# A change to a kernel

A Trainium2 kernel in Tile for eight cores. Each change is traced through the code before it is run; then its result is given, and at the end why.

## The inputs

From the reference program:

~~~python
D_MODEL = 2048
BATCH = 1
SEQ = 256
DEPTH = 2
N_MIXERS = 2
N_HEADS = 16
HEAD_DIM = D_MODEL // N_HEADS
DSA_KV_HEADS = 4
DSA_GROUP = N_HEADS // DSA_KV_HEADS
IDX_HEADS = 16
IDX_DIM = 128
TOPK_MAX = 256
Q_BLOCK = 128
D_FF = 5632
CONV_WIDTH = 3
ROPE_THETA = 10000.0
NORM_EPS = 1e-6
N_A_LAYERS = (DEPTH + 1) // 2
N_B_LAYERS = DEPTH // 2
DSA_Q_COLS = N_HEADS * HEAD_DIM
DSA_KV_COLS = DSA_KV_HEADS * HEAD_DIM
DSA_QI_COLS = IDX_HEADS * IDX_DIM
DSA_KI_COLS = IDX_DIM
DSA_WI_COLS = IDX_HEADS
DSA_IN_COLS = DSA_Q_COLS + 2 * DSA_KV_COLS + DSA_QI_COLS + DSA_KI_COLS + DSA_WI_COLS
kernel_name = "hybrid_stickbreaking_dsa_convffn"
_drawn_inputs = setup_float32
def setup_float32(seed: int = 0) -> dict:
    key = jax.random.key(0)
    ks = jax.random.split(key, 16)
    f32 = jnp.float32
    def nrm(k, shape, fan_in):
        return jax.random.normal(k, shape, f32) * (fan_in ** -0.5)
    def gain(k, shape):
        return 1.0 + 0.02 * jax.random.normal(k, shape, f32)
    return {
        "x": jax.random.normal(ks[0], (BATCH, SEQ, D_MODEL), f32),
        "attn_norm_g": gain(ks[1], (DEPTH, D_MODEL)),
        "ffn_norm_g": gain(ks[2], (DEPTH, D_MODEL)),
        "sb_w_qkv": nrm(ks[3], (N_A_LAYERS, D_MODEL, 3 * N_HEADS * HEAD_DIM), D_MODEL),
        "sb_w_o": nrm(ks[4], (N_A_LAYERS, N_HEADS * HEAD_DIM, D_MODEL), N_HEADS * HEAD_DIM),
        "dsa_w_in": nrm(ks[5], (N_B_LAYERS, D_MODEL, DSA_IN_COLS), D_MODEL),
        "dsa_q_norm_g": gain(ks[6], (N_B_LAYERS, HEAD_DIM)),
        "dsa_k_norm_g": gain(ks[7], (N_B_LAYERS, HEAD_DIM)),
        "dsa_ik_norm_g": gain(ks[8], (N_B_LAYERS, IDX_DIM)),
        "dsa_w_o": nrm(ks[9], (N_B_LAYERS, N_HEADS * HEAD_DIM, D_MODEL), N_HEADS * HEAD_DIM),
        "ffn_w_up": nrm(ks[10], (DEPTH, D_MODEL, 2 * D_FF), D_MODEL),
        "ffn_conv_w": nrm(ks[11], (DEPTH, CONV_WIDTH, 2 * D_FF), CONV_WIDTH),
        "ffn_conv_b": 0.01 * jax.random.normal(ks[12], (DEPTH, 2 * D_FF), f32),
        "ffn_w_down": nrm(ks[13], (DEPTH, D_FF, D_MODEL), D_FF),
    }
def setup_float32(seed=0):
    import zlib
    import numpy as np
    out = dict(_drawn_inputs(seed))
    spreads = {}
    factors = {'dsa_q_norm_g': 8.0, 'dsa_k_norm_g': 8.0, 'dsa_ik_norm_g': 3.512, 'ffn_conv_b': 3.808}
    for name, (base, spread) in spreads.items():
        noise = np.random.default_rng([zlib.crc32(name.encode()), seed]).standard_normal(out[name].shape)
        drawn = base * np.exp(spread * noise) if base else spread * noise
        out[name] = __import__('jax').numpy.asarray(drawn.astype(out[name].dtype))
    for name, factor in factors.items():
        out[name] = (out[name] * factor).astype(out[name].dtype)
    return out
def setup_inputs():
    return {k: jnp.asarray(v).astype(jnp.bfloat16) for k, v in setup_float32(0).items()}
~~~

## The kernel

This version passes the check below. Parts that the changes do not touch are left out, as marked.

~~~python
import math
import numpy as np
import concourse.bass as bass
from concourse import mybir
F32 = mybir.dt.float32
BF = mybir.dt.bfloat16
FP = mybir.dt.float16
ALU = mybir.AluOpType
ACT = mybir.ActivationFunctionType
AX = mybir.AxisListType
G = [list(range(8))]
AGB = 4
K1 = 5
EPS = 1e-6
NEG = -1.0e30
SC = 1.0 / math.sqrt(128.0)
def input_shard_spec():
    eight = ("core_a", "core_b", "hbm")
    return {
        "sb_w_o": (None, None, eight),
        "dsa_w_o": (None, None, eight),
        "ffn_w_down": (None, None, eight),
    }
# ... lines 24 to 37 left out
def kernel(tc, ins, outs):
# ... lines 39 to 46 left out
    with es:
# ... lines 48 to 52 left out
        def bank(name):
            return pp.tile([128, 512], F32, name=name, tag="mm", bufs=5)
        def small(name, dt=F32):
            return pp.tile([128, 2048 // mybir.dt.size(dt)], dt, name=name, tag="sm", bufs=3)
        wz = ap_.tile([128, 128], BF, name="wz", tag="dg", bufs=2)
        nc.gpsimd.memset(wz[:], 0.0)
        wps = bank("warm")
        def warm(n):
            for _ in range(n):
                nc.tensor.matmul(wps[:, 0:128], wz[:], wz[:], start=True, stop=True)
        warm(24)
        x_d = ins["x"][0]
        xt = [ap_.tile([128, 2048], BF, name=f"xt{t}", tag="four", bufs=2) for t in range(2)]
        gst = cp.tile([25, 128], BF, name="gst")
        cst = cp.tile([128, 8 * 128 + 256], F32, name="cst")
        idb = cp.tile([128, 128], BF, name="idb")
        wqkv_d = ins["sb_w_qkv"][0]
        wbig = wp.tile([128, 16, 768], BF, name="wqkv", tag="win", bufs=1)
        def lqkv(j, eng, k0=0, k1=16):
            eng.dma_start(
                out=wbig[:, k0:k1, j * 256 : (j + 1) * 256],
                in_=wqkv_d[k0 * 128 : k1 * 128, bass.ds(pid * 256 + j * 2048, 256)].rearrange("(k p) c -> p k c", p=128),
            )
# ... lines 76 to 87 left out
        xo_t = ap_.tile([128, 2, 256], BF, name="xo_t", tag="k1", bufs=K1)
        nc.sync.dma_start(out=xo_t[:], in_=x_d[:, bass.ds(pid * 256, 256)].rearrange("(b p) f -> p b f", p=128))
        def load_wo(name, eng):
            w = wp.tile([128, 16, 256], BF, name=name, tag="wo", bufs=1)
            eng.dma_start(out=w[:], in_=ins[name][0].rearrange("(k p) c -> p k c", p=128))
            return w
# ... lines 94 to 100 left out
        cstg = ap_.tile([11, 8, 128], BF, name="cstg", tag="t2", bufs=4)
# ... lines 102 to 121 left out
        def load_up(l):
            w = wp.tile([128, 16, 1408], BF, name=f"up{l}", tag="up", bufs=1)
            u_d = ins["ffn_w_up"][l]
            eng, p_ = (nc.scalar, pida) if l == 0 else (nc.sync, pid)
            def part(d0, half, c0, n, k0=0, k1=16):
                off = p_ * 704 + half * 5632 + c0
                eng.dma_start(
                    out=w[:, k0:k1, d0 : d0 + n],
                    in_=u_d[k0 * 128 : k1 * 128, bass.ds(off, n)].rearrange("(k p) c -> p k c", p=128),
                )
            def chunk(c, half):
                if half == 0:
                    part(c * 352, 0, c * 352, 352)
                elif c == 0:
                    part(768, 1, 0, 352)
                else:
                    part(1120, 1, 352, 288)
                    part(704, 1, 640, 64)
# ... lines 140 to 153 left out
        def gate_on(eng, cell, fn):
            (eng.copy if eng is nc.scalar else eng.tensor_copy)(cell, epst[0:1, :])
            fn()
        def load_down(l):
            eng = nc.scalar if l == 0 else nc.sync
            d = ins["ffn_w_down"][l].rearrange("(r q) c -> r q c", q=704)
            w = wp.tile([128, 8, 5, 256], BF, name=f"dn{l}", tag="dn", bufs=1)
            m = wp.tile([128, 8, 256], BF, name=f"dnm{l}", tag="dnm", bufs=1)
            def chunk(c):
                if c < 4:
                    for r in (2 * c, 2 * c + 1):
                        eng.dma_start(out=w[:, r], in_=d[r, 0:640, :].rearrange("(i p) c -> p i c", p=128))
                else:
                    for u in range(2):
                        eng.dma_start(out=m[u * 64 : u * 64 + 64], in_=d[:, 640:704, :].rearrange("r p c -> p r c"))
# ... lines 169 to 177 left out
        epst = cp.tile([128, 1], F32, name="epst")
        nc.gpsimd.memset(epst[:], EPS)
        mine = cp.tile([128, 8], F32, name="mine")
        nc.sync.dma_start(out=mine[:], in_=own_d[bass.ds(pid, 1), :].to_broadcast([128, 8]))
        lneps = cp.tile([128, 1], F32, name="lneps")
        nc.gpsimd.memset(lneps[:], math.log(EPS))
        idh = cp.tile([128, 128], FP, name="idh")
        gp = cp.tile([128, 25], F32, name="gp")
# ... lines 186 to 188 left out
        def at(shape, dt, name, tag, bufs):
            return ap_.tile(shape, dt, name=name, tag=tag, bufs=bufs)
        turn = [0]
        def stream():
            turn[0] += 1
            return turn[0] % 3
        def exchange(dst, src, prep, ns=4200):
            with tc.collective(replica_groups=G, shared_outs=[dst], sems=1, stream=stream()) as cc:
                (recv,) = cc.sems
                prep()
                inc = cc.remote_dma_broadcast_einops(dst, src, remote_sem=recv, repeat="R p f -> S p R f")
                cc.wait_inc(recv, inc, acquire=[dst], expected_ns=ns)
        class Several:
            def __init__(self, dsts):
                self.dsts, self.n, self.inc = dsts, 0, 0
            def __enter__(self):
                self.cm = tc.collective(replica_groups=G, shared_outs=self.dsts, sems=len(self.dsts), stream=stream())
                self.cc = self.cm.__enter__()
                return self
            def __exit__(self, *a):
                return self.cm.__exit__(*a)
            def send(self, src, ns=3500, part=None, last=True):
                dst, sem = self.dsts[self.n], self.cc.sems[self.n]
                self.inc += self.cc.remote_dma_broadcast_einops(
                    dst if part is None else part, src, remote_sem=sem, repeat="R p f -> S p R f"
                )
                if last:
                    self.cc.wait_inc(sem, self.inc, acquire=[dst], expected_ns=ns)
                    self.n, self.inc = self.n + 1, 0
        def mms(ps, pairs, start=True, stop=True):
            n = len(pairs)
            for i, (l, r) in enumerate(pairs):
                nc.tensor.matmul(ps, l, r, start=start and i == 0, stop=stop and i == n - 1)
        def split(dst_hi, dst_lo, src):
            nc.scalar.copy(dst_hi, src)
            nc.vector.tensor_tensor(dst_lo, src, dst_hi, ALU.subtract)
        def rstd_diag(rs, name, act=False):
            dg = at([128, 128], F32, f"dg_{name}", "dg", 2)
            if act:
                nc.scalar.activation(dg[:], ident, ACT.Copy, scale=rs)
            else:
                nc.vector.tensor_scalar(dg[:], ident, rs, None, ALU.mult)
            return dg
        def bcast_rstd(rs, name, act=False, dg=None):
            if dg is None:
                dg = rstd_diag(rs, name, act)
            ps = small(f"bcp_{name}")
            nc.tensor.matmul(ps[:, 0:128], ones, dg[:], start=True, stop=True)
            bc = at([128, 128], F32, f"bc_{name}", "bc", 3)
            (nc.scalar.copy if act else nc.vector.tensor_copy)(bc[:], ps[:, 0:128])
            return bc
        def rstd_col(ss, name):
            rs = at([128, 1], F32, f"rs_{name}", "rs", 4)
            nc.scalar.activation(rs[:], ss, ACT.Ln, bias=epst[:], scale=1.0 / 2048.0)
            nc.scalar.activation(rs[:], rs[:], ACT.Exp, scale=-0.5)
            return rs
        def go(g, n=1):
            for _ in range(n):
                next(g)
        def fin(g):
            for _ in g:
                pass
# ... lines 251 to 254 left out
        def enter_t(tb, q):
            if (tb, q) == (0, 3):
                ps = pp.tile([128, 1024], BF, name="xtp03", tag="mm", bufs=5)
            else:
                ps = small(f"xtp{tb}{q}", BF)
            xps[tb, q] = ps
            for i in range(4):
                k = q * 4 + i
                nc.tensor.transpose(ps[:, i * 128 : (i + 1) * 128], xt[tb][:, k * 128 : (k + 1) * 128], idb[:])
        def enter_e(tb, q):
            if h0[tb] is None:
                h0[tb] = at([128, 2, 16, 128], FP, f"h0_{tb}", "ag", AGB)
            h, ps = h0[tb], xps.pop((tb, q))
            for i in range(4):
                k = q * 4 + i
                nc.scalar.activation(h[:, 0, k, :], ps[:, i * 128 : (i + 1) * 128], ACT.Copy, scale=gp[:, k : k + 1])
            for i in range(4):
                k = q * 4 + i
                nc.vector.scalar_tensor_tensor(
                    h[:, 1, k, :], ps[:, i * 128 : (i + 1) * 128], gp[:, k : k + 1], h[:, 0, k, :], ALU.mult, ALU.subtract
                )
        def enter_s(tb):
            ss = at([128, 1], F32, f"ss0_{tb}", "ss", 2)
            junk = at([128, 2048], BF, f"junk{tb}", "ag", AGB)
            nc.scalar.activation(junk[:], xt[tb][:], ACT.Square, accum_out=ss[:])
            rc0[tb] = rstd_col(ss[:], f"l0{tb}")
        def enter_bc(tb):
            bc0[tb] = bcast_rstd(rc0[tb][:], f"l0{tb}")
        gsw = cp.tile([128, 3], F32, name="gsw")
        tabc = cp.tile([128, 2, 2, 2, 128], FP, name="tabc")
        tabi = cp.tile([128, 2, 2, 128], F32, name="tabi")
        cvp = cp.tile([128, 8, 12], F32, name="cvp")
# ... lines 287 to 343 left out
        def v0(tb):
            h = h0[tb]
            psv = bank(f"vps{tb}")
            mms(psv[:, 0:256], [(h[:, pr, k, :], wbig[:, k, 512:768]) for pr, k in rhs0])
            v = at([128, 2, 256], FP, f"v{tb}", "v0", 2)
            nc.scalar.activation(v[:, 0, :], psv[:, 0:256], ACT.Copy, scale=rc0[tb][:])
            nc.vector.scalar_tensor_tensor(v[:, 1, :], psv[:, 0:256], rc0[tb][:], v[:, 0, :], ALU.mult, ALU.subtract)
            vv[tb] = v
        O = [None, None]
        def attn0(tb):
            nst = tb + 1
            W = nst * 128
            def t2(name):
                return at([128, 2, 256], F32, f"{name}{tb}", "t2", 4)
# ... lines 358 to 408 left out
        def wo(tb, w, npr, name):
            ps = [bank(f"wo_{name}{f}") for f in range(2)]
            for f in range(2):
                mms(
                    ps[f][:, 0:128],
                    [(w[:, k, f * 128 : f * 128 + 128], O[tb](k, pr)) for k in range(16) for pr in range(npr)],
                )
            return [p[:, 0:128] for p in ps]
        def wo_half(tb, w, name, f, parts):
            ps = bank(f"wo_{name}{f}")
            mms(ps[:, 0:128], [(w[:, k, f * 128 : f * 128 + 128], O[tb](k, 0)) for k in range(16)])
            parts.append(ps[:, 0:128])
        def send_x2(parts, gcol, tb, name, pair, mid0, mid1=None):
# ... lines 422 to 453 left out
            def acc(k, pr):
                f = k % 2
                o = (k // 2) * (n + 2 * f) + pr * 128
                return e16[f][:, o : o + 128]
            R = {"acc": acc, "two": True}
            def recv():
                ss = at([128, 1], F32, f"ss_{name}", "ss", 2)
                s8 = at([128, 8], F32, f"s8_{name}", "m8", 2)
                nc.scalar.activation(s8[:], evs[1][:, :, n // 2], ACT.Copy, accum_out=ss[:])
                R["rs"] = rstd_col(ss[:], name)
                R["dg"] = rstd_diag(R["rs"][:], name, True)
            def recv_bc():
                R["bc"] = bcast_rstd(R["rs"][:], name, True, R["dg"])
            R["recv"], R["recv_bc"] = recv, recv_bc
            return R
        def send_x(parts, gcol, tb, name, pair, mid=None, act=False):
# ... lines 470 to 493 left out
            def acc(k, pr):
                o = (k // 2) * st_ + pr * 256 + (k % 2) * 128
                return e16[:, o : o + 128]
            R = {"acc": acc}
            def recv():
                ss = at([128, 1], F32, f"ss_{name}", "ss", 2)
                if act:
                    s8 = at([128, 8], F32, f"s8_{name}", "m8", 2)
                    nc.scalar.activation(s8[:], ev[:, :, nf // 2], ACT.Copy, accum_out=ss[:])
                else:
                    nc.vector.tensor_reduce(ss[:], ev[:, :, nf // 2], AX.X, ALU.add)
                R["rs"] = rstd_col(ss[:], name)
            def recv_bc():
                R["bc"] = bcast_rstd(R["rs"][:], name, act)
            R["recv"], R["recv_bc"] = recv, recv_bc
            return R
        halos = [cp.tile([128, 11, 2], F32, name="halo0")]
        halo1 = cp.tile([128, 11, 2], FP, name="halo1")
        HB = {0: 0, 1: 1, 5: 2, 6: 3, 2: 4, 3: 5, 7: 6, 8: 7, 10: 8, 4: 9, 9: 10}
        ncb = cp.tile([128, 11], F32, name="ncb")
        PIECES = [((0, 1), (5, 2), (3, 4)), ((0, 1), (2, 3), (5, 4))]
# ... lines 515 to 520 left out
            def lhs(k, j):
                if j == 10:
                    return ws[:, k, 640:768]
                o = (j // 5) * 768 + (j % 5) * 128
                return ws[:, k, o : o + 128]
            def slot(i):
                if i == 5 or i == 2:
                    return 1, int(i == 2)
                return (0 if i < 2 else 2), (i in (1, 4)) * npr
            def piece(i):
                pi, s0 = slot(i)
                if pi not in src:
                    src[pi] = at([128, 4, 128], FP, f"pc{l}{tb}{pi}", "pc", 2)
                return src[pi], s0
            def at_unit(q, fn):
                later.setdefault(q, []).append(fn)
# ... lines 537 to 554 left out
            def stage2(q, j, ut, c, w):
                nc.vector.scalar_tensor_tensor(c[:], ut[:, 1:129], w(1), c[:], ALU.mult, ALU.add)
                nc.vector.scalar_tensor_tensor(c[:], ut[:, 0:128], w(0), c[:], ALU.mult, ALU.add)
                if j < 5:
                    gate(j, c[:], 128)
                elif j < 10:
                    glu(q, j - 5, cv[j][:], 128)
                else:
                    gate(5, c[0:64, :], 64)
                    vs = at([64, 128], F32, f"vs{l}{tb}", "lo", 1)
                    nc.scalar.copy(vs[:], c[64:128, :])
                    at_unit(q + 2, lambda: glu(q + 1, 5, vs[:], 64))
            def gate(i, g, np_):
                s = at([128, 128], F32, f"s{l}{tb}{i}", "sl", 3)
                se = s[0:np_, :]
                nc.scalar.activation(se, g, ACT.Exp, scale=-1.0)
                nc.scalar.activation(se, se, ACT.Ln, bias=1.0)
                nc.scalar.activation(se, se, ACT.Exp, scale=-1.0)
                sg[i] = (s, g)
            def glu(q, i, v, np_):
                s, g = sg.pop(i)
                se = s[0:np_, :]
                p, s0 = piece(i)
                nc.vector.tensor_tensor(se, se, g, ALU.mult)
                if npr == 1 and np_ == 128:
                    nc.vector.tensor_tensor(p[:, s0, :], se, v, ALU.mult)
                else:
                    nc.vector.tensor_tensor(se, se, v, ALU.mult)
                    nc.scalar.copy(p[0:np_, s0, :], se)
                    at_unit(q + 2, lambda: low_part(i, s, p, s0, np_))
                if i in (1, 2):
                    at_unit(q + 2, lambda: gather(i - 1, lambda: None))
            def low_part(i, s, p, s0, np_):
                if np_ == 128:
                    nc.vector.tensor_tensor(p[:, s0 + 1, :], s[:], p[:, s0, :], ALU.subtract)
                else:
                    nc.vector.tensor_tensor(s[0:64, :], s[0:64, :], p[0:64, s0, :], ALU.subtract)
                    nc.scalar.copy(p[64:128, s0, :], s[0:64, :])
            def gather(pi, prep):
                n = 2 * npr if pi != 1 else npr + 1
                t = piece(PIECES[l][pi][0])[0]
                ev = at([128, 8, n, 128], FP, f"pv{l}{tb}{pi}", "ag", AGB)
                exchange(ev[:].rearrange("p r s t -> p r (s t)"), t[:, 0:n, :].rearrange("p s t -> p (s t)"), prep)
                res.append((ev, n))
            def vec(q):
                if q == 0:
                    R["recv"]()
                    R["recv_bc"]()
                stage1(q, q >= 9)
                for fn in later.pop(q, []):
                    fn()
                if q >= 9:
                    for fn in later.pop(q + 1, []):
                        fn()
            for q, j in enumerate(order):
                pso = bank(f"up{l}{tb}{q}")[:, 0:128]
                psb[j] = pso
                mms(pso, [(lhs(k, j), acc(k, pr)) for k in range(16) for pr in range(npr)])
                if q < 10:
                    vec(q)
                    yield
            def prep():
                vec(10)
                for q in range(11, 15):
                    for fn in later.pop(q, []):
                        fn()
            gather(2, prep)
            yield
        dgw = cp.tile([128, 11, 3, 128], FP, name="dgw")
        def diag(j):
            for x in range(3):
                nc.scalar.activation(dgw[:, j, x, :], ident, ACT.Copy, scale=cvp[:, 3 + x, j : j + 1])
        class Up1:
            def __init__(self, tb, R, ws, res):
                self.tb, self.R, self.ws, self.res = tb, R, ws, res
                self.src = {}
            def slot(self, i):
                pi = 0 if i < 2 else (1 if i < 4 else 2)
                if pi not in self.src:
                    self.src[pi] = at([128, 2, 128], FP, f"pd{self.tb}{pi}", "pc" if pi < 2 else "pd", 2 if pi < 2 else 1)
                return self.src[pi], ({5: 0, 4: 1}[i] if pi == 2 else i % 2)
            def mm(self, Gs, split=False):
                banks = [bank(f"up1{self.tb}{G[0]}") for G in Gs]
                self.mm_to(Gs, banks, split)
                return banks
            def mm_to(self, Gs, banks, split=False, only=None):
                acc, ws = self.R["acc"], self.ws
                steps = [range(0, 16, 2), range(1, 16, 2)] if split else [range(16)]
                for u, ks in enumerate(steps):
                    for G, ps in zip(Gs, banks):
                        for n, j in enumerate(G):
                            if only is not None and n not in only:
                                continue
                            o = 640 if j == 10 else (j // 5) * 768 + (j % 5) * 128
                            mms(
                                ps[:, n * 128 : n * 128 + 128],
                                [(ws[:, k, o : o + 128], acc(k, 0)) for k in ks],
                                u == 0 and (n == 0 or not split),
                                u == len(steps) - 1 and (n == len(G) - 1 or not split),
                            )
            def ev(self, G, ps):
                n, tb = len(G), self.tb
                ut = at([128, 4, 130], FP, f"ug{tb}{G[0]}", "ug", 4)
                bc = bc3(self.R["bc"][:], n)
                nc.vector.tensor_tensor(
                    ut[:, 0:n, 2:130], ps[:, 0 : n * 128].rearrange("p (a b) -> p a b", a=n), bc, ALU.mult
                )
                st = HB[G[1]] - HB[G[0]] if n > 1 else 1
                h = halo1[:, HB[G[0]] : HB[G[0]] + (n - 1) * st + 1 : st, :]
                if tb == 0:
                    nc.vector.memset(ut[:, 0:n, 0:2], 0.0)
                    nc.vector.tensor_copy(h, ut[:, 0:n, 128:130])
                else:
                    nc.vector.tensor_copy(ut[:, 0:n, 0:2], h)
                return ut
            def cv(self, G, ut):
                if self.tb == 0:
                    cs = []
                    for n, j in enumerate(G):
                        c = at([128, 128], F32, f"c1{self.tb}{j}", "cv", 4)
                        nc.scalar.activation(c[:], ut[:, n, 2:130], ACT.Copy, scale=cvp[:, 5, j : j + 1])
                        cs.append(c)
                    for n, j in enumerate(G):
                        for x in range(2):
                            nc.vector.scalar_tensor_tensor(
                                cs[n][:], ut[:, n, x : x + 128], cvp[:, 3 + x, j : j + 1], cs[n][:], ALU.mult, ALU.add
                            )
                    return lambda n, p0=0, p1=128: cs[n][p0:p1, :]
                c = small(f"cv1{self.tb}{G[0]}")
                for n, j in enumerate(G):
                    mms(c[:, n * 128 : n * 128 + 128], [(dgw[:, j, x, :], ut[:, n, x : x + 128]) for x in range(3)])
                return lambda n, p0=0, p1=128: c[p0:p1, n * 128 : n * 128 + 128]
            def gate(self, G, c):
                ng = sum(1 for j in G if j < 5 or j == 10)
                if ng == 0:
                    return
                s = at([128, 2, 128], F32, f"sg{self.tb}{G[0]}", "t2", 4)
                m = 64 if G[0] == 10 and ng == 1 else 128
                for n in range(ng):
                    j = G[n]
                    mj = 64 if j == 10 else 128
                    nc.scalar.activation(s[0:mj, n, :], c(n, 0, mj), ACT.Exp, bias=ncb[0:mj, j : j + 1], scale=-1.0)
                    if mj == 64 and ng > 1:
                        nc.scalar.copy(s[64:128, n, :], ident[64:128, :])
                nc.scalar.activation(s[0:m, 0:ng, :], s[0:m, 0:ng, :], ACT.Ln, bias=1.0)
                nc.scalar.activation(s[0:m, 0:ng, :], s[0:m, 0:ng, :], ACT.Exp, scale=-1.0)
                return s
            def gate2(self, G, c, s, sg):
                ng = sum(1 for j in G if j < 5 or j == 10)
                for n in range(ng):
                    j = G[n]
                    mj = 64 if j == 10 else 128
                    nc.vector.scalar_tensor_tensor(
                        s[0:mj, n, :], c(n, 0, mj), cvp[0:mj, 7, j : j + 1], s[0:mj, n, :], ALU.add, ALU.mult
                    )
                    sg[5 if j == 10 else j] = s[0:mj, n, :]
                    if j == 10:
                        vs = at([64, 128], F32, f"vs1{self.tb}", "lo", 1)
                        nc.scalar.activation(vs[:], c(n, 64, 128), ACT.Identity, bias=cvp[64:128, 7, 10:11])
                        p, s0 = self.slot(5)
                        nc.vector.tensor_tensor(p[0:64, s0, :], s[0:64, n, :], vs[:], ALU.mult)
                        nc.vector.memset(p[64:128, s0, :], 0.0)
            def val(self, G, c, sg):
                for n, j in enumerate(G):
                    if 5 <= j < 10:
                        p, s0 = self.slot(j - 5)
                        nc.vector.scalar_tensor_tensor(
                            p[:, s0, :], c(n), cvp[:, 7, j : j + 1], sg.pop(j - 5), ALU.add, ALU.mult
                        )
            def gather(self, pi, prep):
                prep()
                ev = tail_ev[self.tb * 3 + pi]
                tail.send(self.src[pi][:].rearrange("p s t -> p (s t)"), 3000)
                self.res.append((ev, 2))
        tail = tail_ev = None
        def up1_packed(U):
            groups = [[0, 1, 5, 6], [2, 3, 7, 8], [10, 4, 9]]
            ps = []
            for n, G in enumerate(groups[:2]):
                ps.append(U.mm([G])[0])
                if n == 0:
                    U.R["recv"]()
                    U.R["recv_bc"]()
                yield
            ps.append(bank(f"up1{U.tb}g2"))
            U.mm_to(groups[2:], ps[2:], only=(0,))
            yield
            U.mm_to(groups[2:], ps[2:], only=(1, 2))
            yield
            uts = [U.ev(G, p) for G, p in zip(groups[:2], ps)]
            cs = [U.cv(groups[0], uts[0])]
            yield
            uts.append(U.ev(groups[2], ps[2]))
            ss = [U.gate(groups[0], cs[0])]
            yield
            for pi, G in enumerate(groups):
                U.slot(PIECES[1][pi][0])
                if pi > 0:
                    cs.append(U.cv(G, uts[pi]))
                    ss.append(U.gate(G, cs[pi]))
                def prep():
                    sg = {}
                    U.gate2(G, cs[pi], ss[pi], sg)
                    U.val(G, cs[pi], sg)
                U.gather(pi, prep)
                if pi > 0:
                    yield
        def up1_stream(U):
            groups = [[10], [0, 5], [1, 6], [2, 7], [3, 8], [4], [9]]
            send = {2: 0, 4: 1, 6: 2}
            sg, ps, us, cs, ss = {}, {}, {}, {}, {}
            def ev(n):
                us[n] = U.ev(groups[n], ps[n])
            def cv(n):
                cs[n] = U.cv(groups[n], us[n])
                ss[n] = U.gate(groups[n], cs[n])
            def back(n):
                U.gate2(groups[n], cs[n], ss[n], sg)
                U.val(groups[n], cs[n], sg)
                if n in send:
                    U.gather(send[n], lambda: None)
            def mm(n):
                ps[n] = U.mm([groups[n]])[0]
            ps[0], ps[1] = U.mm(groups[:2], True)
            U.R["recv"]()
            U.R["recv_bc"]()
            yield
            mm(2)
            ev(0)
            ev(1)
            cv(0)
            yield
            cv(1)
            mm(3)
            ev(2)
            back(0)
            yield
            cv(2)
            back(1)
            yield
            mm(4)
            ev(3)
            cv(3)
            back(2)
            mm(5)
            ev(4)
            cv(4)
            back(3)
            mm(6)
            ev(5)
            cv(5)
            back(4)
            ev(6)
            yield
            cv(6)
            back(5)
            back(6)
            yield
        def wslots(l, pi, r, npr):
            w, m = DN[l]
            out_ = []
            sl = 0
            for i in PIECES[l][pi]:
                if i == 5:
                    out_.append((sl, m[:, r, :]))
                    sl += 1
                else:
                    for pr in range(npr):
                        out_.append((sl, w[:, r, i, :]))
                        sl += 1
            return out_
        def down0(tb, res, parts):
            ps = [bank(f"dn{tb}{f}") for f in range(2)]
            for pi in range(3):
                ev, n = res[pi]
                for f in range(2):
                    mms(
                        ps[f][:, 0:128],
                        [
                            (w[:, f * 128 : f * 128 + 128], ev[:, r, s, :])
                            for r in range(8)
                            for s, w in wslots(0, pi, r, 2)
                        ],
                        start=pi == 0,
                        stop=pi == 2,
                    )
                    if pi == 2:
                        parts.append(ps[f][:, 0:128])
                        yield
                if pi < 2:
                    yield
        qi, ki, wic = [None, None], [None, None], [None, None]
        q1, k1, v1 = [[None, None], [None, None]], [None, None], [None, None]
        def swap_rope(ps, tb, slot, name):
            sw = at([128, 128], F32, f"sw_{name}", "r5", 4)
            nc.scalar.copy(sw[0:64, :], ps[64:128, :])
            nc.scalar.copy(sw[64:128, :], ps[0:64, :])
            t1 = at([128, 128], F32, f"t1_{name}", "r5", 4)
            if slot is None:
                ct_, st_ = cosT[:, tb * 128 : tb * 128 + 128], sinT[:, tb * 128 : tb * 128 + 128]
            else:
                ct_, st_ = tabi[:, tb, 0, :], tabi[:, tb, 1, :]
            nc.vector.tensor_tensor(t1[:], ps, ct_, ALU.mult)
            nc.vector.tensor_tensor(sw[:], sw[:], st_, ALU.mult)
            nc.vector.tensor_tensor(t1[:], t1[:], sw[:], ALU.add)
            return t1
        def head_sq(ps, name):
            sq = at([128, 128], F32, f"hsq_{name}", "r5", 4)
            nc.scalar.activation(sq[:], ps, ACT.Square)
            return sq
        def head_ss(sq, n):
            sp_ = small("hss")
            nc.tensor.matmul(sp_[:, 0 : n * 128], ones, sq, start=True, stop=True)
            return sp_
        def head_rms(sp_, n, R, r):
            e2 = R["e2"][:] if n == 1 else bc3(R["e2"][:], n)
            sp3 = sp_[:, 0 : n * 128]
            if n > 1:
                sp3 = sp3.rearrange("p (a b) -> p a b", a=n)
            nc.vector.scalar_tensor_tensor(r, sp3, 1.0 / 128.0, e2, ALU.mult, ALU.add)
            nc.scalar.activation(r, r, ACT.Ln)
            nc.scalar.activation(r, r, ACT.Exp, scale=-0.5)
            return r
        kp2 = [(k, pr) for k in range(16) for pr in range(2)]
        def idx(tb, R, pay_out):
            acc = R["acc"]
            nst = tb + 1
            W = nst * 128
            sets = [kp2]
            if "two" in R:
                sets = [[(k, pr) for k, pr in kp2 if k % 2 == f] for f in range(2)]
            ns_ = len(sets)
            psw = small(f"wi{tb}")
            ps = bank(f"ip{tb}")
            pk = ps[:, 0:128]
            pq = [None, None]
            def wi_part(u):
                mms(psw[:, 0:16], [(acc(k, pr), win[:, k, 384:400]) for k, pr in sets[u]], start=u == 0, stop=u == ns_ - 1)
            def ki_pairs(u):
                return [(win[:, k, 256:384], acc(k, pr)) for k, pr in sets[u]]
            def qi_part(hh, u):
                if u == 0:
                    pq[hh] = bank(f"iq{tb}{hh}")[:, 0:128]
                mms(
                    pq[hh],
                    [(win[:, k, hh * 128 : hh * 128 + 128], acc(k, pr)) for k, pr in sets[u]],
                    start=u == 0,
                    stop=u == ns_ - 1,
                )
            if ns_ == 2:
                wi_part(0)
                mms(pk, ki_pairs(0), stop=False)
                qi_part(0, 0)
                yield
                qi_part(1, 0)
                yield
            u = ns_ - 1
            wi_part(u)
            R["recv"]()
            yield
            wc = at([128, 2], F32, f"wic{tb}", "wi", 2)
            wm = at([128, 2, 8], F32, f"wim{tb}", "wim", 2)
            nc.vector.tensor_tensor(wm[:], psw[:, 0:16].rearrange("p (r h) -> p h r", h=2), mine[:].unsqueeze(1).to_broadcast([128, 2, 8]), ALU.mult)
            nc.vector.tensor_reduce(wc[:], wm[:], AX.X, ALU.add)
            kis = ki_pairs(u)
            two = "two" in R
            def bc_e2(when):
                if when == 0:
                    R["recv_bc"]()
                else:
                    e2 = at([128, 128], F32, f"e2_{tb}", "b2", 2)
                    nc.scalar.activation(e2[:], R["bc"][:], ACT.Ln)
                    nc.scalar.activation(e2[:], e2[:], ACT.Exp, bias=lneps[:], scale=-2.0)
                    R["e2"] = e2
            cutp = len(kis) - 12
            mms(pk, kis[:cutp], start=u == 0, stop=False)
            if two:
                bc_e2(0)
            mms(pk, kis[cutp:], start=False)
            if two:
                bc_e2(1)
            sq = head_sq(pk, f"i{tb}")
            rr = swap_rope(pk, tb, 2, f"i{tb}")
            yield
            t = at([128, 2, 2, 128], FP, f"qi{tb}", "qk", 4)
            kt = at([128, 2, 128], FP, f"ki{tb}", "ki", 2)
            ki[tb] = kt
            r = at([128, 2, 256], F32, f"rl{tb}", "t2", 4)
            def q_out(hh):
                rq = swap_rope(pq[hh], tb, None, f"q{tb}{hh}")
                split(t[:, 0, hh, :], t[:, 1, hh, :], rq[:])
            qi_part(0, u)
            hs = head_ss(sq[:], 1)
            if not two:
                bc_e2(0)
            q_out(0)
            if not two:
                bc_e2(1)
            yield
            hr = head_rms(hs, 1, R, at([128, 128], F32, f"hr_i{tb}", "r5", 4)[:])
            nc.vector.tensor_tensor(rr[:], rr[:], hr, ALU.mult)
            split(kt[:, 0, :], kt[:, 1, :], rr[:])
            qi_part(1, u)
            q_out(1)
            yield
            def score(hh):
                lg = bank(f"lg{tb}{hh}")
                for st in range(nst):
                    o = st * 128
                    mms(lg[:, o : o + 128], [(t[:, a, hh, :], ki[st][:, b, :]) for a, b in P3])
                return lg
# ... lines 966 to 983 left out
        SB = [None, None]
        def topk(tb, ev):
            W = (tb + 1) * 128
# ... lines 987 to 1009 left out
        def vproj1(tb, R):
            ps = bank(f"v1p{tb}")
            mms(ps[:, 0:128], [(R["acc"](k, 0), win[:, k, 400:528]) for k in range(16)])
            v = at([128, 128], FP, f"v1_{tb}", "v1", 2)
            nc.scalar.activation(v[:], ps[:, 0:128], ACT.Copy, scale=R["rs"][:])
            v1[tb] = v
# ... lines 1016 to 1043 left out
        def attn1(tb):
            nst = tb + 1
            W = nst * 128
# ... lines 1047 to 1079 left out
            def prep():
                for hh in range(2):
                    o = hh * 128
                    mms(op[:, o : o + 128], [(v1[st][:], pt[:, hh, st * 128 : st * 128 + 128]) for st in range(nst)])
                nc.scalar.copy(pay[:], op[:, 0:256])
            exchange(ev[:], pay[:], prep, 3500)
            O[tb] = lambda k, pr: ev[:, k // 2, (k % 2) * 128 : (k % 2) * 128 + 128]
            yield
        def down1(tb, res):
            nh = tb + 1
            n = 256 // nh
            ps = [bank(f"fd{tb}{h}") for h in range(nh)]
            for pi in range(3):
                ev, _ = res[pi]
                for h in range(nh):
                    mms(
                        ps[h][:, 0:n],
                        [(ev[:, r, s, :], w[:, h * n : h * n + n]) for r in range(8) for s, w in wslots(1, pi, r, 1)],
                        start=pi == 0,
                        stop=pi == 2,
                    )
                    if pi == 0:
                        for f in range(h * 2 // nh, (h + 1) * 2 // nh):
                            o = f * 128 - h * n
                            nc.tensor.matmul(ps[h][:, o : o + 128], xown[tb][:, f, :], ident, start=False, stop=False)
                yield
            yo = at([128, 256], BF, f"yo{tb}", "yo", 2)
            for h in range(nh):
                (nc.scalar.copy if h == 0 else nc.vector.tensor_copy)(yo[:, h * n : h * n + n], ps[h][:, 0:n])
                tail.send(yo[:, h * n : h * n + n], 3000, ya_ev[tb][:, :, h * n : h * n + n], h == nh - 1)
            nc.sync.dma_start(out=out[0, tb * 128 : (tb + 1) * 128, :].rearrange("p (r f) -> p r f", r=8), in_=ya_ev[tb])
            yield
        DN = [None, None]
        for q in range(4):
            enter_t(0, q)
        warm(8)
        for q in range(4):
            enter_e(0, q)
        enter_s(0)
        enter_s(1)
        qk0(0, 0)
        qk0(0, 1)
        A, B = attn0(0), attn0(1)
        for q in range(3):
            enter_t(1, q)
        go(A)
        for q in range(3):
            enter_e(1, q)
        up0, lu0 = load_up(0)
        DN[0], ld0 = load_down(0)
        lu0[0]()
        v0(0)
        enter_t(1, 3)
        enter_e(1, 3)
        go(A)
        qk0(1, 0)
        go(A)
        qk0(1, 1)
        lu0[1]()
        params()
        go(B)
        pw = wo(0, wo0, 2, "l00")
        RA = send_x(pw, 18, 0, "f00", True, mid=lambda: go(B))
        v0(1)
        lu0[2]()
        go(B)
        wi_d = ins["dsa_w_in"][0]
        win = wp.tile([128, 16, 912], BF, name="win1", tag="win", bufs=1)
        kva = nc.scalar.snap(pida // 2)
        def lwin(dst0, n, off):
            nc.scalar.dma_start(out=win[:, :, dst0 : dst0 + n], in_=wi_d[:, bass.ds(off, n)].rearrange("(k p) c -> p k c", p=128))
        def lki():
            nc.scalar.dma_start(out=win[:, :, 256:400], in_=wi_d[:, 5120:5264].rearrange("(k p) c -> p k c", p=128))
        lw = [
            lki,
            lambda: lwin(0, 256, pida * 256 + 3072),
            lambda: lwin(400, 128, kva * 128 + 2560),
            lambda: lwin(784, 128, kva * 128 + 2048),
            lambda: lwin(528, 256, pida * 256),
        ]
        resA, resB = [], []
        UA = ffn_up(0, 0, RA, up0, 2, resA)
        go(UA, 2)
        lu0[3]()
        go(UA, 2)
        ld0[0]()
        pw = wo(1, wo0, 2, "l01")
        RB = send_x(pw, 18, 1, "f01", True, mid=lambda: go(UA))
        ld0[1]()
        for c in range(2, 5):
            ld0[c]()
            go(UA)
        go(UA)
        fin(UA)
        UB = ffn_up(0, 1, RB, up0, 2, resB)
        pA, pB = [], []
        DA = down0(0, resA, pA)
        go(DA)
        go(UB)
        for j in range(3):
            diag(j)
        go(DA)
        lw[0]()
        for j in range(3, 5):
            diag(j)
        fin(DA)
        XA = send_x(pA, 16, 0, "a10", True, mid=lambda: go(UB))
        lw[1]()
        go(UB)
        diag(5)
        go(UB)
        lw[2]()
        diag(6)
        go(UB)
        lw[3]()
        diag(7)
        go(UB)
        evA, evB = [], []
        IA = idx(0, XA, evA)
        go(IA)
        diag(8)
        go(UB)
        go(IA)
        lw[4]()
        go(IA)
        wo1 = load_wo("dsa_w_o", nc.scalar)
        diag(9)
        go(UB)
        go(IA)
        diag(10)
        go(UB)
        go(UB)
        go(IA, 2)
        fin(UB)
        up1, lu1 = load_up(1)
        DB = down0(1, resB, pB)
        go(DB)
        TA = topk(0, evA[0])
        go(TA)
        gate_on(nc.vector, up1[0:1, 0, 0:1], lu1[0])
        fin(TA)
        go(DB)
        vproj1(0, XA)
        QA = qkproj1(0, XA)
        go(QA, 4)
        go(DB)
        DN[1], ld1 = load_down(1)
        XB = send_x2(pB, 16, 1, "a11", True, lambda: go(DB), lambda: go(QA))
        gate_on(nc.scalar, up1[0:1, 8, 768:769], lu1[1])
        fin(QA)
        S = attn1(0)
        IB = idx(1, XB, evB)
        go(IB)
        go(S)
        go(IB, 2)
        go(S)
        go(IB)
        go(S)
        go(IB)
        go(S)
        gate_on(nc.scalar, up1[0:1, 0, 1120:1121], lu1[2])
        go(IB)
        QB = qkproj1(1, XB)
        go(QB)
        go(IB)
        go(QB)
        go(IB)
        pw = []
        wo_half(0, wo1, "l10", 0, pw)
        R1 = send_x2(pw, 20, 0, "f10", False, lambda: wo_half(0, wo1, "l10", 1, pw))
        TB = topk(1, evB[0])
        go(TB, 3)
        go(QB, 2)
        vproj1(1, XB)
        gate_on(nc.scalar, up1[0:1, 8, 1120:1121], lambda: (lu1[3](), [f() for f in ld1]))
        go(QB)
        go(TB)
        go(QB)
        SBn = attn1(1)
        go(TB)
        fin(QB)
        go(TB)
        res1A, res1B = [], []
        V1 = up1_packed(Up1(0, R1, up1, res1A))
        go(V1)
        go(SBn)
        fin(TB)
        go(V1)
        go(SBn)
        go(V1)
        go(SBn, 2)
        go(V1, 2)
        pw2 = []
        wo_half(1, wo1, "l11", 0, pw2)
        R2 = send_x2(pw2, 20, 1, "f11", False, lambda: wo_half(1, wo1, "l11", 1, pw2))
        tbuf = [at([128, 2, 8, 2, 128], FP, f"pv1{i}", "ag", AGB) for i in range(3)]
        tail_ev = [tbuf[i // 2][:, i % 2] for i in range(6)]
        yb = at([128, 2, 8, 256], BF, "yab", "ag", AGB)
        ya_ev = [yb[:, i] for i in range(2)]
        tail = Several([e.rearrange("p r s t -> p r (s t)") for e in tail_ev] + ya_ev)
        with tail:
            go(V1)
            D1 = down1(0, res1A)
            V2 = up1_stream(Up1(1, R2, up1, res1B))
            go(V2)
            go(V1)
            go(V2)
            fin(V1)
            go(D1)
            go(V2, 2)
            go(D1)
            go(V2)
            go(D1)
            fin(V2)
            fin(D1)
            fin(down1(1, res1B))
~~~

## The check

Each version is built for the chip and then run in the instruction-level simulator with its race detector on. The run must end, and the outputs must be finite and agree with the reference within bounds. A version can fail by a data race, a semaphore race, a deadlock, NaN or inf, wrong values, a read of memory that it has not written, or a refusal by the build. The simulator fills memory that was never written with NaN and refuses most reads of bytes that still belong to an earlier tile. Tile gives a tile its slot at its first write; tiles of one tag take their slots in the order in which the code first writes them, while other ready work may be reordered; a deadlock over slots is found when the kernel is built.

## Change 1, to the kernel above

~~~diff
--- before.py
+++ after.py
@@ -757,8 +757,7 @@
                     U.gate2(G, cs[pi], ss[pi], sg)
                     U.val(G, cs[pi], sg)
                 U.gather(pi, prep)
-                if pi > 0:
-                    yield
+                yield
         def up1_stream(U):
             groups = [[10], [0, 5], [1, 6], [2, 7], [3, 8], [4], [9]]
             send = {2: 0, 4: 1, 6: 2}
@@ -1278,15 +1277,15 @@
         ya_ev = [yb[:, i] for i in range(2)]
         tail = Several([e.rearrange("p r s t -> p r (s t)") for e in tail_ev] + ya_ev)
         with tail:
-            go(V1)
+            go(V1, 2)
             D1 = down1(0, res1A)
             V2 = up1_stream(Up1(1, R2, up1, res1B))
-            go(V2)
+            go(V2, 2)
             go(V1)
+            go(D1)
             go(V2)
             fin(V1)
-            go(D1)
-            go(V2, 2)
+            go(V2)
             go(D1)
             go(V2)
             go(D1)
~~~

### Trace

1. The diff, hunk by hunk.
 - `up1_packed`: the `yield` after `U.gather(pi, prep)` becomes unconditional, so there is a new stop after piece 0.
 - `with tail:`: `go(V1)` becomes `go(V1, 2)`, and `go(V2)` becomes `go(V2, 2)`.
 - Same block: `go(D1)` moves above a `go(V2)` and `fin(V1)`, and `go(V2, 2)` becomes `go(V2)`.
 - Touched: the interleaving of V1, V2 and D1 over tags "ug", "cv", "t2", "lo", "pc", "pd", "mm". No shape or index changes.

2. Yield counts. Before the tail, V1 has advanced 1+1+1+2 = 5 times. `go(V1, 2)` therefore runs advance 6 (`ev` of group 2, gate of group 0) and then piece 0 with its send. `go(V2, 2)` runs up to `cv(0)`. `go(V1)` runs piece 1. `go(D1)` uses `res[0]`, which exists. `go(V2)` is the third advance: `cv(1)`, `mm(3)`, `ev(2)`, `back(0)`. `fin(V1)` runs piece 2. The next `go(V2)` is the fourth: `cv(2)`, `back(1)`. D1 takes `res[1]`, V2 takes its fifth, D1 takes `res[2]`, then both finish. No generator is exhausted early, and no `res` index is missing.

3. Does `tail.send` still match `self.dsts[self.n]` to its `ev`? The sends are A0, A1, A2 (in `fin(V1)`), then B0 and B1 in the fifth V2 advance, B2 in `fin(V2)`, then ya0 and ya1. That is n = 0..7 against `tail_ev[tb * 3 + pi]`, then `ya_ev`. The pairing closes.

4. `halo1`: V1 writes all its groups by advance 6. V2's first read is in `ev(0)`, later in code. Those bytes are ready.

5. "ug", 4 slots. V1 takes three, and V2 `ev(0)` takes the fourth. `ev(1)` needs group 0's slot, whose last read, `U.cv(groups[0], uts[0])`, came at advance 5. `ev(2)` follows `cv(0)` and V1's cv of group 1. `ev(3)` follows `fin(V1)`. All reuse has earlier readers.

6. "t2", 4 slots: group 0's gate tile ends at piece 0, V2's [10] lives from `cv(0)` to `back(0)`, and V1's group 1 ends within piece 1. At most three are live. "cv" belongs to tb 0 alone. "pc", 2 slots: first writes run pd00, pd01, then pd10 in `back(1)` and pd11 in `back(3)`; each older tile has its send written earlier. These close.

7. "pd" has one slot: `"pc" if pi < 2 else "pd", 2 if pi < 2 else 1`. Who writes it first? `back(0)` calls `gate2` on [10], which does `p, s0 = self.slot(5)`, giving pi = 2, and `nc.vector.tensor_tensor(p[0:64, s0, :], ...)`. That is the first write of pd12, and it now stands in V2's third advance. V1's group [10, 4, 9] first writes pd02 in `fin(V1)`, one statement later. The earlier order had `fin(V1)` before V2's third advance.

8. When is pd12 released? Its column 1 is filled by `val` of [9] in `back(6)`, needing `sg` from [4]. Its last reader is the send in `U.gather(send[6], ...)`, B2, in `fin(V2)`. So pd02's first write must wait for B2, because tiles of one tag get slots in code order of first writes.

9. Can B2 complete without A2? Its matmuls and activations need nothing from pd02, and "ug", "t2" and "lo" still leave room for them. The sends, however, belong to one `tc.collective` on one stream, written A2, B0, B1, B2, with `cc.wait_inc(sem, ...)` after each. A2 reads pd02. If that order holds, B2 stands behind A2, A2 behind the pd02 writes, and those behind the release of pd12: a cycle. The Trainium skill does not say how this collective orders its sends. Only a scheduler hoisting B2 past A2 would escape. D1's third advance and its ya0 send also wait on A2.

10. "lo", one slot: tb 1's `vs` is written and consumed inside `back(0)`, then tb 0's follows. It frees by itself, although tb 0's reader writes pd02 and so blocks too.

11. Weighing: counts, send pairing and the other tags hold. The fault is the reversed first-write order in the single-slot "pd": a tile kept until the last V2 send precedes one needed by an earlier send. The bytes are guarded by the slot wait, so a race or stale read is less likely than a stop. The expected first failure is a slot deadlock found at build; the remaining doubt is the freedom to reorder sends.

Verdict before the run: it deadlocks (chance of passing: 7 in 100).

### Result

The version deadlocked.

~~~text
concourse.bass_interp.DeadlockException: Deadlock detected!
Tile pd02_3806 (needed by I-3828, InstTensorTensor from kernel.py::715) is waiting for a slot of tag 'pd' of pool 'ap' (bufs=1); all of that tag's slots are held by pd12_3803.
If the tiles on a line above must be live at the same time, raise bufs= for their tag or give some of them another tag.
Core 0, ins I-3829, InstMemset from kernel.py::716 deadlocked waiting for instruction I-3828, InstTensorTensor from kernel.py::715 to start in instruction I-3829
Core 0, ins I-3830, InstTensorScalarPtr from kernel.py::707 deadlocked waiting for instruction I-3829, InstMemset from kernel.py::716 to start in instruction I-3830
Core 0, ins I-3831, InstTensorScalarPtr from kernel.py::721 deadlocked waiting for instruction I-3830, InstTensorScalarPtr from kernel.py::707 to complete in instruction I-3831
Core 0, ins I-3832, InstRemoteDMABroadcastHostgenTriggerAnt from kernel.py::212 deadlocked waiting for instruction I-3829, InstMemset from kernel.py::716 to complete in instruction I-3832
Core 0, ins I-3832, InstRemoteDMABroadcastHostgenTriggerAnt from kernel.py::212 deadlocked waiting for instruction I-3831, InstTensorScalarPtr from kernel.py::721 to complete in instruction I-3832
Core 0, ins I-3832, InstRemoteDMABroadcastHostgenTriggerAnt from kernel.py::212 deadlocked waiting for instruction I-3828, InstTensorTensor from kernel.py::715 to complete in instruction I-3832
Core 0, ins I-3833, InstRemoteWaitInc from kernel.py::216 deadlocked waiting for instruction I-3832, InstRemoteDMABroadcastHostgenTriggerAnt from kernel.py::212 to complete in instruction I-3833
Core 0, ins I-3845, InstTensorScalarPtr from kernel.py::707 deadlocked waiting for instruction I-3831, InstTensorScalarPtr from kernel.py::721 to start in instruction I-3845
Core 0, ins I-3847, InstTensorScalarPtr from kernel.py::721 deadlocked waiting for instruction I-3845, InstTensorScalarPtr from kernel.py::707 to co
~~~

## Trying a fix

Steps 7 to 9 found this: `pd12_3803` holds the one slot of tag 'pd', so `pd02_3806` (I-3828) cannot start and send I-3832 waits. `fin(V1)` must precede V2's third advance. Reordering is chosen because the room for bufs=2 is unprinted.

~~~diff
--- before.py
+++ after.py
@@ -1284,6 +1284,6 @@
             go(V1)
             go(D1)
+            fin(V1)
             go(V2)
-            fin(V1)
             go(V2)
             go(D1)
~~~

Now pd02 is written first and released by A2 before `back(0)` writes pd12. The new yield and early D1 stay. Send order is unchanged. "lo" follows the same order; "ug", "t2", "pc" and the five "mm" banks find earlier readers for each reuse. D1's early matmuls need only A0, and V1's last piece uses no matmul. A hidden fault in left-out lines is the main risk, and a small one. Chance of passing: 92 in 100.

The patched version passed the check.

The pass confirms that with `fin(V1)` ahead of V2's third advance the slots close; the patched version was not run on a chip. The patch cures the fault for the check. It gives up the place of that advance ahead of V1's last piece, and keeps the new `yield` and the earlier `go(D1)`. A second "pd" slot is untried. "D1's early matmuls need only A0" holds among the sends alone: they also read `xown` and the down weights.

## Why change 1 failed

By the check's stated rule, tiles of one tag take their slots in the code order of first writes. Before the change, `fin(V1)` stood ahead of V2's third advance, so the tile of the earlier send came first on the one-slot tag. The change put `back(0)` ahead of `fin(V1)`: pd12, whose last reader is B2, took the slot before pd02, which A2 reads.

The return path need not rest on the sends. The printed edge into I-3845 says "to start" and leads from one Vector instruction to a later one, so it is likely Vector order. The Vector write of `back(6)` that completes the holder is later still, so it likely stands behind the waiting first write: a cycle.

On a chip. The build stops while the instructions are being ordered, so no program exists and nothing reaches a chip.

On a chip. The build stops while the instructions are being ordered, so no program exists and nothing reaches a chip.

The trace in hindsight. The verdict was right. Steps 7 and 8 decided it, and they hold.

Step 9 is incomplete: it asks only about "matmuls and activations" and rests the return path on the order of sends, an assumption it admits. The printed edges that lead from pd02's first write to later compute run through Vector instructions; those into I-3832 and I-3833 lead only to send A2 and its wait. "Only a scheduler hoisting B2 past A2 would escape" names a move that any escape needs, since A2 reads pd02 and pd02 waits for B2. That move is likely not enough: the Vector writes of pd12 would have to move as well. The `cc.wait_inc` calls it lists hold no engine by default.

The result shows that no such reordering rescued the build, and the patched version shows that restoring the order of first writes is enough. Whether the sends alone would close the cycle was not run.

To carry over. When generators sharing a tag are re-interleaved, list that tag's first writes in the new code order. Check that each holder's last use can be reached without any instruction that waits for the tile due to take its slot (with one slot, the next tile), same-engine order included.
